# A change to a kernel

A Trainium2 kernel in raw Bass. Each change is traced through the code before it is run; then its result is given, and at the end why.

## The inputs

From the reference program:

~~~python
D_MODEL = 1024
BATCH = 1
SEQ = 256
DEPTH = 1
N_HEADS = 8
HEAD_DIM = 64
ATTN_WIDTH = N_HEADS * HEAD_DIM
ROPE_THETA = 10000.0
MOBA_BLOCK = 256
MOBA_TOPK = 3
Q_CHUNK = 64
SSM_GROUP_SIZE = 16
SSM_GROUPS = 32
SSM_WIDTH = SSM_GROUPS * SSM_GROUP_SIZE
SSM_STATE = 64
DT_MIN = 0.001
DT_MAX = 0.1
IN_WIDTH = SSM_WIDTH + 3 * ATTN_WIDTH + 2 * D_MODEL
N_EXPERTS = 32
TOP_K = 4
D_FF = D_MODEL
SWIGLU_ALPHA = 1.702
SWIGLU_LIMIT = 7.0
MOE_BLOCK = 128
NORM_EPS = 1e-6
NEG_INF = -1e30
DEPTH_2 = 4
N_MIXERS = 3
N_CONV_LAYERS = (DEPTH_2 + 2) // 3
N_POOL_LAYERS = (DEPTH_2 + 1) // 3
N_ATTN_LAYERS = DEPTH_2 // 3
CONV_WIDTH = 3
POOL_WINDOWS = (2, 4, 8, 16)
N_POOL_GROUPS = len(POOL_WINDOWS)
POOL_GROUP_CH = D_MODEL // N_POOL_GROUPS
HEAD_DIM_2 = 128
N_HEADS_2 = D_MODEL // (2 * HEAD_DIM_2)
Q_BLOCK = 128
NUM_BUCKETS = 32
MAX_DISTANCE = 128
D_FF_2 = ((8 * D_MODEL // 3 + 255) // 256) * 256
EPS = 1e-6
_drawn_inputs = setup_inputs
def setup_inputs(seed=0):
    out = dict(first_inputs(seed))
    for name, value in second_inputs(seed + 1).items():
        if name != "x":
            out[name + "_2"] = value
    return out
def setup_inputs(seed=0):
    import zlib
    import numpy as np
    out = dict(_drawn_inputs(seed))
    spreads = {}
    factors = {'ssm_lam_re': 8.0, 'b_gate': 8.0, 'b_up': 8.0, 'b_down': 8.0, 'lambda_k1_2': 8.0}
    for name, (base, spread) in spreads.items():
        noise = np.random.default_rng([zlib.crc32(name.encode()), seed]).standard_normal(out[name].shape)
        drawn = base * np.exp(spread * noise) if base else spread * noise
        out[name] = jnp.asarray(drawn.astype(out[name].dtype))
    for name, factor in factors.items():
        out[name] = (out[name] * factor).astype(out[name].dtype)
    return out
~~~

## The kernel

This version passes the check below. Parts that the changes do not touch are left out, as marked.

~~~python
from contextlib import ExitStack
import numpy as np
import concourse.bass as bass
from concourse import mybir
ALU = mybir.AluOpType
ACT = mybir.ActivationFunctionType
AX_X = mybir.AxisListType.X
F32 = mybir.dt.float32
F32R = mybir.dt.float32r
I32 = mybir.dt.int32
P = 128
T = 256
# ... lines 13 to 20 left out
E, TOPK, F = 32, 4, 1024
CAP = 64
HALF = 512
EXTRA = T * TOPK // CAP
BLOCKS = E + EXTRA + 1
# ... lines 26 to 33 left out
HEADS2, HD2 = 4, 128
# ... lines 35 to 39 left out
PIECE = 16 * P
SLOTS = 12
PRE_SLOTS = 8
RAW = 6
AHEAD = 4
EARLY = 1
EXPERT_PIECES = 12
# ... lines 47 to 49 left out
ARENA = 17300
# ... lines 51 to 53 left out
class Columns:
    def __init__(self):
        self.n, self.at = 0, {}
    def add(self, name, width):
        self.at[name] = (self.n, width)
        self.n += width
PAR = Columns()
for _name, _w in (("c", KC), ("ada_b", 6 * KC), ("norm_g", 4 * KC), ("lam_re", ST), ("lam_im", ST), ("log_dt", ST),
                  ("b_re", SC * P), ("b_im", SC * P), ("c_re", ST * 32), ("c_im", ST * 32), ("ssm_d", SC),
                  ("router_w", KC * E), ("router_b", E),
                  ("norm_g2", LAYERS * 4 * KC), ("conv_w", 2 * 3 * KC), ("pool_scale", KC), ("lambdas", 4),
                  ("subln", 2), ("rel_bias", HEADS2)):
    PAR.add(_name, _w)
CON = Columns()
for _name, _w in (("ident", P), ("ones", P), ("before", P), ("rotate", P), ("causal", P), ("flip", P),
                  ("inv_freq", 1), ("eps", 1), ("slot", CAP), ("block", BLOCKS),
# ... lines 70 to 86 left out
def constants():
    out = np.zeros((P, CON.n), np.float32)
    def put(name, value):
        at, w = CON.at[name]
        out[: value.shape[0], at:at + w] = value
# ... lines 92 to 105 left out
    put("eps", np.full((P, 1), EPS))
    put("slot", np.tile(np.arange(CAP), (P, 1)))
    put("block", np.tile(np.arange(BLOCKS), (P, 1)))
# ... lines 109 to 115 left out
        self.engine, self.sem, self.n, self.before = engine, sem, 0, 0
# ... lines 117 to 120 left out
ADA_FIRST = 4
ADA_GROUPS = 6 * D // 512
ADA_HEADS = 8
assert ADA_GROUPS == ADA_FIRST + ADA_HEADS
def order_ahead_of_experts():
    ada = [("w_ada", t) for t in range(2 * ADA_GROUPS)]
    order = ada[:2 * ADA_FIRST] + [("w_in", t) for t in range(8)]
    for n in range(HEADS):
        order.append(("w_in", 8 + n))
        if n < ADA_HEADS:
            order += ada[2 * (ADA_FIRST + n):2 * (ADA_FIRST + n) + 2]
    order += [("w_attn", 0), ("w_glu", 0), ("w_attn", 1), ("w_ssm", 0), ("w_ssm", 1)] + [("w_out", t) for t in range(4)]
    return order
PRE = order_ahead_of_experts()
FRONT_SPLITS = ("y_a", 0, 1, 2, "y_s", 3, 4, "h0", 5, "h1", 6)
N_PRE = len(PRE)
GATES_AT = 2 * ADA_FIRST + 8
ATTN_AT = GATES_AT + HEADS + 2 * ADA_HEADS
# ... lines 139 to 144 stand in the diff
FFN_HEAD, FFN_BODY, FFN_TRIPS, FFN_TAIL = 5, 6, (FC2 - 3) // 2, 4
LAYER_AT = [sum(MIXER_PIECES[:i]) + i * FFN_PIECES for i in range(LAYERS)]
N_LATE = sum(MIXER_PIECES) + LAYERS * FFN_PIECES
assert EXPERT_PIECES == SLOTS and FFN_BODY == RAW and EXPERT_PIECES == 2 * RAW and FFN_HEAD + FFN_BODY * FFN_TRIPS == FFN_PIECES - FFN_TAIL
MIXER_H, FFN_H = (0, 0, 3, 5), (1, 2, 4, 6)
REGIONS = ((0, 0), (0, 1), (1, 0), (1, 1))
BY_HALF = ((0, 0), (1, 0), (0, 1), (1, 1))
RESULTS = 2 * LAYERS + 1
def result_signals():
    table, n = [[("out_done", i + 1) for i in range(4)]], 4
    for layer in range(LAYERS):
        first, end = LAYER_AT[layer], LAYER_AT[layer] + MIXER_PIECES[layer]
        if layer == POOL_LAYER:
            table.append([("out_done", n + i + 1) for i in range(3)] + [("late_pieces_read", end)])
            n += 3
        else:
            table.append([("out_done", n + 1), ("late_pieces_read", end - 2), ("out_done", n + 2), ("late_pieces_read", end)])
# ... lines 162 to 170 left out
GAIN_ROW = [k + (k > POOL_RESULT) for k in range(RESULTS)]
GAIN_ROW[POOL_RESULT] += 1
POOL_ROW = POOL_RESULT
def gain_block(row):
    if row == 0:
        return 4 * LAYERS + 1
    if row == POOL_ROW:
        return 4 * LAYERS
    k = GAIN_ROW.index(row)
    return 4 * ((k - 1) // 2) + (1 if k % 2 else 3)
def late_fills(n):
    return n // RAW + 1
def build(nc, io):
    with ExitStack() as ctx:
        sems = {}
        def sem(name):
            if name not in sems:
                sems[name] = ctx.enter_context(nc.semaphore(name))
            return sems[name]
        def sb(name, shape, dt=F32):
            return ctx.enter_context(nc.sbuf_tensor(name, shape, dt))
        with nc.sbuf_tensor("ring", [P, SLOTS, PIECE], F32) as ring:
            pass
        ring_parts = sb("ring_parts", [P, SLOTS, PIECE], F32R)
        with nc.sbuf_tensor("x", [P, KC, T], F32) as x:
            pass
        x_parts = sb("x_parts", [P, KC * T], F32R)
# ... lines 198 to 218 stand in the diff
        subln = sb("subln", [P, 2])
        with nc.sbuf_tensor("arena", [P, ARENA], F32) as arena:
            pass
        arena_parts = sb("arena_parts", [P, ARENA], F32R)
        stats = sb("stats", [P, 16])
        line_dram = nc.dram_tensor("line_scratch", [HEADS2, 2 * T], F32, kind="Internal")
        gain_dram = nc.dram_tensor("gain_scratch", [(4 * LAYERS + 2) * KC, P], F32, kind="Internal")
        def shaped(v, dims):
            if len(dims) == 2:
                return v.rearrange("p (a b) -> p a b", b=dims[1])
            if len(dims) == 3:
                return v.rearrange("p (a b c) -> p a b c", b=dims[1], c=dims[2])
            return v
        def view(at, *dims):
            return shaped(arena[:, at:at + int(np.prod(dims))], dims)
        def parts(at, *dims):
            return shaped(arena_parts[:, at:at + int(np.prod(dims))], dims)
        def pa(name, *dims):
            at, w = PAR.at[name]
            return shaped(par[:, at:at + w], dims)
# ... lines 239 to 241 left out
        def across(v, n):
            return v.unsqueeze(2).broadcast_to([v.shape[0], v.shape[1], n])
        def along(v, n):
            return v.unsqueeze(1).broadcast_to([v.shape[0], n, v.shape[1]])
        mixed = view(0, KC, T)
        squares = view(2048, KC, T)
        ident, ones = co("ident"), co("ones")
        s_wre, s_wim, s_tmp, s_re = (view(n * 1024, 4, T) for n in range(4))
        s_im = view(16272, 4, T)
        u_s, q_a, k_a = view(4096, SC, T), view(5120, SC, T), view(6144, SC, T)
        v_a = view(7168, TT, HEADS * HD)
        y_s, y_a = view(8192, SC, T), view(9216, SC, T)
        gates = view(10240, 2 * KC, T)
        probs, probs_t = view(14336, 3 * P), view(14720, 3 * P)
        cos_t, sin_t, rope_t, rope_k = (view(15104 + n * T, T) for n in range(4))
        smx, sng, ssum, srec = (view(16128 + 2 * n, TT) for n in range(4))
        (ssm_dt, ssm_th, ssm_k, ssm_sa, ssm_ca, ssm_sin, ssm_cos, ssm_ar, ssm_r, lb_re, lb_im, f_re, f_im, ssm_den, ssm_a,
         ssm_b, pw_re, pw_im, pw_a, pw_b) = (view(10240 + n * ST, ST) for n in range(20))
        ssm_rad = view(16144, ST)
        ph_re = ring[:, 8:10, :].rearrange("p a (b t) -> p (a b) t", t=T)
        ph_im = ring[:, 10:12, :].rearrange("p a (b t) -> p (a b) t", t=T)
# ... lines 263 to 269 stand in the diff
        g_tok = view(12800, HALF)
        hg = view(8704, 4, 2, CAP)
        act_t = view(9216, 4, 2, CAP)
        sel_t = view(9728, T)
        wts_t = view(12288, T)
        act_e, e_s, e_u, e_g = (view(13312 + n * HALF, HALF) for n in range(4))
        sel = view(15360, TT, CAP)
        picked_r = parts(15488, P)
        sel_w = view(15616, TT, P)
        posm = view(16256, TT, E)
        wts = view(16320, TT, E)
        lg = view(16384, TT, E)
        msk = view(16448, TT, E)
        eqm = view(16512, TT, E)
        cum = view(16576, TT, E)
        top = view(16640, TT, 8)
        nv1, need, wsum_t, wrec = (view(16656 + 2 * n, TT) for n in range(4))
        cnt, extra, start, end_, exc = (view(16664 + n * E, E) for n in range(5))
        owner = view(16824, BLOCKS)
        ahead = view(16824 + BLOCKS, BLOCKS)
        ended = view(13312, BLOCKS, E)
        ada_parts = (ada_sum[:], diagonal[:].rearrange("p a i -> p (a i)"))
        spare = diagonal[:].rearrange("p a i -> p (a i)").rearrange("p (m t) -> p m t", t=T)
# ... lines 293 to 297 left out
        spread_t = lnv[:].rearrange("p (t i) -> p t i", i=P)
# ... lines 299 to 308 left out
        o_tok = view(12288, 2, TT, 2 * HD2)
        hank = view(14336, HEADS2, 384)
        p2 = (view(15872, 2, T), spare)
        p2a = view(16384, T)
        p2b = view(16640, T)
        p2t = (view(16896, TT, P), view(13312, TT, P))
        mx2, ng2, sm2 = (view(17152 + 4 * n, 2, 2) for n in range(3))
        rc2 = view(17164, 2)
        o_sum, o_ln, o_rstd = (view(17166 + 2 * n, TT) for n in range(3))
        f_g, f_s, f_u = (view(6144 + 512 * n, 2, T) for n in range(3))
        f_a = view(7680, 2, T)
        f_parts = tuple(parts(8192 + 1024 * n, 2, 2, T) for n in range(2))
        psum = ctx.enter_context(nc.psum_tensor("psum", [P, 8, 512], F32))
        def halves(b, n=1):
            return psum[:, b:b + n, :].rearrange("p a (m t) -> p (a m) t", t=T)
        y_a_parts = (parts(4096, SC, T), parts(5120, SC, T))
        y_s_parts = (parts(3072, SC, T), parts(8192, SC, T))
        h_parts = ((parts(12288, 4, T), parts(13312, 4, T)), (parts(10240, 4, T), parts(11264, 4, T)))
# ... lines 327 to 334 stand in the diff
        def low_part(engine, n):
            s = n % RAW
            return engine.tensor_tensor(ring_parts[:, s, :], ring[:, s, :], ring_parts[:, RAW + s, :], ALU.subtract)
        late = sem("late_pieces_read")
        def wide(half):
            return slice(HALF * half, HALF * half + HALF)
        def tok(t):
            return slice(P * t, P * t + P)
        def place_of(c):
            return 4 * (c // 4) + 2 * (c % 2) + (c % 4) // 2
        def side(half):
            return slice(CAP * half, CAP * half + CAP)
        def row(name, index):
            return io[name][bass.ds(index, 1), :, :].rearrange("a p n -> (a p) n")
        block = ctx.enter_context(nc.Block())
        @block.sync
        def _(sp):
            sp.dma_start(par[:], io["par"][:]).then_inc(sem("par_in"), 16)
            for n, (name, t) in enumerate(PRE):
                if n >= PRE_SLOTS:
                    sp.wait_ge(pieces, n + 1 - PRE_SLOTS)
                sp.dma_start(ring[:, n % PRE_SLOTS, :], io[name][t]).then_inc(full[n % PRE_SLOTS], 16)
                if n == 0:
                    sp.dma_start(x[:], io["x"][:]).then_inc(sem("x_in"), 16)
                    sp.dma_start(con[:], io["con"][:]).then_inc(sem("con_in"), 16)
                    sp.dma_start(pos_i[:], io["pos"][:]).then_inc(sem("pos_in"), 16)
            sp.wait_ge(sem("phases_read"), 1)
            last_use = [(i, i % PRE_SLOTS) for i in range(N_PRE - PRE_SLOTS, N_PRE)]
            last_use += [(ATTN_AT + 2 + i, PRE_SLOTS + i % 4) for i in (3, 4, 5, 6)]
# ... lines 364 to 375 stand in the diff
                if n < RAW:
                    sp.wait_ge(pieces, blocks * EXPERT_PIECES + (N_PRE + n + 1 - EXPERT_PIECES))
                else:
                    sp.wait_ge(late, n + 1 - RAW)
                sp.dma_start(ring[:, n % RAW, :], io[name][t]).then_inc(late_full[n % RAW], 16)
            for layer in range(LAYERS):
                n = LAYER_AT[layer]
                for t in range(MIXER_PIECES[layer]):
                    load_late(n + t, f"w_mix{layer}", t)
                n, t0 = n + MIXER_PIECES[layer], layer * FFN_PIECES
                for t in range(FFN_HEAD + FFN_BODY):
                    load_late(n + t, "w_ffn", t0 + t)
                with sp.Fori(1, FFN_TRIPS) as i:
                    for t in range(FFN_HEAD, FFN_HEAD + FFN_BODY):
                        sp.wait_ge(late, i * FFN_BODY + (n + t + 1 - RAW))
                        sp.dma_start(ring[:, (n + t) % RAW, :], row("w_ffn", i * FFN_BODY + (t0 + t))
                                     ).then_inc(late_full[(n + t) % RAW], 16)
                for t in range(FFN_PIECES - FFN_TAIL, FFN_PIECES):
                    load_late(n + t, "w_ffn", t0 + t)
            for i, (t, half) in enumerate(REGIONS):
                sp.wait_ge(sem("out_ready"), i + 1)
                cols = slice(4 * half, 4 * half + 4)
                sp.dma_start(io["out"][:, cols, tok(t)], x[:, cols, tok(t)]).then_inc(sem("out_written"), 16)
            sp.wait_ge(sem("out_written"), 4 * 16)
        @block.tensor
        def _(pe):
# ... lines 402 to 404 left out
            def blocks_of(slot):
                return ring[:, slot, :].rearrange("p (b c) -> p b c", c=P)
# ... lines 407 to 410 left out
            def slot_parts(n):
                return ring_parts[:, RAW + n % RAW, :], ring_parts[:, n % RAW, :]
            def norm_sums(b, chunks=range(KC)):
# ... lines 414 to 418 left out
                if c == KC - 1:
                    last.then_inc(sem("norm_sums"), 1)
                    at["norm"] += 1
            def next_slot():
                slot = at["piece"] % PRE_SLOTS
                pe.wait_ge(full[slot], 16 * (at["piece"] // PRE_SLOTS + 1))
# ... lines 425 to 427 left out
            norm_sums(6)
            pe.wait_ge(sem("lam2_ready"), 1)
            mm(psum[0:HEADS2, 5, 0:2 * T - 1], pa("rel_bias")[0:BUCKETS, :], co("bucket")[0:BUCKETS, :],
# ... lines 431 to 433 left out
            def conditioning(bank):
                for half in range(2):
                    slot = next_slot()
                    for k in range(4):
                        last = mm(psum[32 * k:32 * k + 32, bank, :], cond[:, 4 * half + k:4 * half + k + 1].broadcast_to([P, 32]),
                                  ring[:, slot, k * 512:(k + 1) * 512], start=half == 0, stop=half == 1,
                                  skip_group_check=True, tile_position=(0, 32 * k))
                    last.then_inc(pieces, 1)
# ... lines 442 to 451 left out
            def pair(src, ready=None):
# ... lines 453 to 464 left out
                last.then_inc(pieces, 1)
                at["pair"] += 1
            def ssm_in(part):
# ... lines 468 to 472 left out
                for m, w in enumerate((pa("b_re", SC, P), pa("b_im", SC, P))):
# ... lines 474 to 506 left out
            for half in range(2):
                slot = next_slot()
                for k in range(4 * half, 4 * half + 4):
                    for t in range(TT):
                        last = mm(psum[:, t, :], h[:, k, t * P:(t + 1) * P], ring[:, slot, (k % 4) * 512:(k % 4 + 1) * 512],
                                  start=k == 0, stop=k == KC - 1)
                last.then_inc(pieces, 1)
# ... lines 514 to 542 left out
            def gates_of(head):
# ... lines 544 to 549 left out
                last.then_inc(pieces, 1)
# ... lines 551 to 574 left out
            def quad(src, b):
# ... lines 576 to 580 left out
                last.then_inc(pieces, 1)
# ... lines 582 to 585 left out
            def split_quad(name, src, b, i):
# ... lines 587 to 593 left out
                last.then_inc(pieces, 1)
# ... lines 595 to 602 left out
            def end_pair(last):
                last.then_inc(pieces, 1)
# ... lines 605 to 628 left out
            for n in range(2):
# ... lines 630 to 633 left out
                norm_sums(6, (range(4), range(4, 6))[n])
            norm_sums(6, range(KC - 2, KC))
            norm_sums(7)
            def turn_x(t):
# ... lines 638 to 640 left out
                last.then_inc(sem("tokens_turned"), 1)
# ... lines 642 to 662 left out
            last.then_inc(sem("tokens_turned"), 1)
# ... lines 664 to 686 left out
            def expert_weights(n, expert):
                pe.wait_ge(full[n], expert * 16 + 16 * (fills_before[n] + 1))
                return ring[:, n, :]
            def hidden(which, expert):
                bank, at_ = 4 + which, 4 * which
                mm(psum[:, bank, :], picked_r, bias[:, which, :], start=True, stop=False, skip_group_check=True)
                for n in range(2):
                    w = [expert_weights(at_ + 2 * n + half, expert) for half in range(2)]
# ... lines 695 to 698 left out
                    last.then_inc(pieces, 2)
# ... lines 700 to 710 left out
            def down(b, expert):
                pe.wait_ge(sem("act_t_ready"), b + 1)
                for n in range(4):
# ... lines 714 to 720 left out
                    last.then_inc(pieces, 1)
# ... lines 722 to 741 left out
            turn(psum[0:KC, 7, 2 * P:3 * P], coef[:, 3, :], ident).then_inc(sem("tokens_turned"), 1)
# ... lines 743 to 751 left out
            for t in range(TT):
                for half in range(2):
                    last = mm(psum[:, 2 * t + half, :], wts_t[0:E, tok(t)], b_down[0:E, wide(half)],
# ... lines 755 to 760 left out
            pe.wait_ge(sem("tables"), 2)
            blocks = pe.value_load(nblk[0:1, 0:1], min_val=E, max_val=E + EXTRA)
            final = pe.value_load(nblk[0:1, 1:2], min_val=E - 1, max_val=E + EXTRA - 1)
            with pe.Fori(1, final) as b:
                expert = pe.value_load(etab[0:1, bass.ds(b, 1)], min_val=0, max_val=E - 1)
# ... lines 766 to 826 left out
            def two(pair_, *at_):
                return tuple(p[(slice(None),) + at_] for p in pair_)
# ... lines 829 to 875 left out
            def out_product(src, ready, first=KC - 2, between=None):
# ... lines 877 to 891 left out
                head, rest = range(0, first), range(first, KC)
# ... lines 893 to 901 left out
            def diff_attention(ready):
# ... lines 903 to 918 left out
                pe.wait_ge(sem("hankel_in"), 16 * HEADS2)
# ... lines 920 to 956 left out
                for n in range(HEADS2 * TT):
                    if n + 2 < HEADS2 * TT:
# ... lines 959 to 964 left out
                values(HEADS2 * TT - 1)
                turn_out(HEADS2 - 2)
                out_product(h2, (sem("o2_low"), 0), KC // 2, lambda: turn_out(HEADS2 - 1))
            def ffn(layer):
                n0 = at["late"]
                it = layer * FC2
                def hidden_pair(n, i, buf, more=0, first=False):
                    for half in range(2):
                        w = late_weights(n + half, more)
                        for k in range(KC):
                            if first and half == 0:
# ... lines 976 to 984 left out
                        if first and half == 0:
# ... lines 986 to 1000 left out
                hidden_pair(n0, it + 1, 0, first=True)
# ... lines 1002 to 1004 left out
                with pe.Fori(0, FFN_TRIPS) as i:
# ... lines 1006 to 1037 left out
        def _(act):
# ... lines 1039 to 1041 left out
            def rstd_of(b, dst=rstd):
                at["norm"] += 1
                act.wait_ge(sem("norm_sums"), at["norm"])
                if 1 < at["norm"] <= 4:
                    act.wait_ge(sem("rstd_used"), at["norm"] - 1)
                step(go(lnv[:], psum[:, b, 0:T], ACT.Ln, bias=co("eps"), scale=1.0 / D))
                go(dst[:], lnv[:], ACT.Exp, scale=-0.5).then_inc(sem("rstd_ready"), 1)
            def squares_of(src, waits=None):
                if at["norm"] >= 1:
                    act.wait_ge(sem("norm_sums"), at["norm"])
# ... lines 1052 to 1072 left out
            go(line[:, 0:2 * T - 1], psum[0:HEADS2, 5, 0:2 * T - 1], ACT.Copy).then_inc(sem("line_read"), 1)
            go(lam_e[:], psum[:, 7, 0:2], ACT.Exp).then_inc(sem("line_read"), 1)
            def conditioning_copy(n, bank, piece):
                act.wait_ge(pieces, piece + 2)
# ... lines 1077 to 1088 left out
            def pair_out(dst, piece, fn=ACT.Copy, scale=1.0, squared=None):
                act.wait_ge(pieces, piece + 1)
# ... lines 1091 to 1104 left out
            for t in range(TT):
                act.wait_ge(pieces, n)
# ... lines 1107 to 1122 left out
            def columns_out(head):
                if head >= 0:
                    act.wait_ge(sem("ada_summed"), ADA_FIRST + head + 1)
                    at_ = 4 * (ADA_FIRST + head)
                    go(ada[:].rearrange("p a c -> p (a c)")[:, at_:at_ + 4], psum[:, 1, 0:4], ACT.Copy).then_inc(sem("ada_read"), 1)
            for head in range(HEADS):
                softmax_exp(head)
                act.wait_ge(pieces, gates_at(head) + 1)
# ... lines 1131 to 1140 left out
            def piece_high(i):
                n = ATTN_AT + 2 + i
                act.wait_ge(full[n % PRE_SLOTS], 16 * (n // PRE_SLOTS + 1))
                if i >= 4:
                    act.wait_ge(pieces, n - 4 + 1)
# ... lines 1146 to 1151 left out
            for half in range(2):
                for which in range(2):
                    act.dma_start(bias_raw[side(half), which, :],
                                  io["bias"][:, which * F + half * HALF:which * F + (half + 1) * HALF]
# ... lines 1156 to 1160 left out
            act.wait_ge(pieces, ATTN_AT + 2)
# ... lines 1162 to 1175 left out
            act.wait_ge(sem("norm_sums"), at["norm"])
            for i in range(4):
                pair_out(mixed[:, 2 * i:2 * i + 2, :], n, scale=1.0 / 8, squared=squares[:, 2 * i:2 * i + 2, :])
                n += 1
                if i == 1:
                    act.wait_ge(sem("bias_in"), 4 * 16)
                    for at_ in (E, 3 * E):
                        go(high[at_:at_ + E], bias_raw[at_:at_ + E], ACT.Copy).then_inc(sem("bias_split"), 1)
                    for at_ in (0, 2 * E):
                        go(bias[at_:at_ + E], bias_raw[at_:at_ + E], ACT.Copy).then_inc(sem("bias_split"), 1)
                if i == 2:
                    act.wait_ge(sem("line_read"), 2)
                    act.dma_start(line_dram.ap()[:, 0:2 * T - 1], line[:, 0:2 * T - 1]).then_inc(sem("line_out"), 16)
# ... lines 1189 to 1195 left out
            def x_turned_out(t):
                act.wait_ge(sem("tokens_turned"), 2 * t + 1)
# ... lines 1198 to 1200 left out
            act.dma_start(b_down[0:E, :], io["bias"][0:E, 2 * F:3 * F]).then_inc(sem("b_down_in"), 16)
# ... lines 1202 to 1205 left out
            act.wait_ge(sem("tokens_turned"), 2)
# ... lines 1207 to 1215 left out
                go(g_tok, psum[:, 6, :], ACT.Copy).then_inc(sem("g_tok_ready"), 1)
            def turned_out(b):
                act.wait_ge(sem("g_turned"), b + 1)
                go(hg, psum[:, 6, :].rearrange("p (m h c) -> p m h c", h=2, c=CAP), ACT.Copy).then_inc(sem("hg_ready"), 1)
            act.preload_act_table_set("sigmoid_and_others")
            gathered_out(0)
            turned_out(0)
            def load_gain(row):
                if row >= RESULTS + 1:
                    return
                act.dma_start(gains[:, (row + 1) % 2, :], bass.AP(gain_dram, gain_block(row) * D, [[0, P], [1, D]])
                              ).then_inc(sem(f"gain_in{row % 2}"), 16)
            act.wait_ge(sem("tokens_turned"), 4)
            step(go(gains_t[:, 0:P], psum[:, 7, 0:P], ACT.Copy))
            step(go(gains_t[0:KC, P:3 * P], psum[0:KC, 7, P:3 * P], ACT.Copy))
            rows = 4 * LAYERS * KC
            act.dma_start(gain_dram.ap()[0:rows, :], gains_t[:, 0:P]).then_inc(sem("gain_out"), 16)
# ... lines 1233 to 1240 stand in the diff
                act.wait_ge(pieces, b * EXPERT_PIECES + (N_PRE + GATE_DONE))
                go(e_s, psum[:, 4, :], ACT.Sigmoid, scale=ALPHA).then_inc(sem("e_s_ready"), 1)
            def expert_turned(b):
                act.wait_ge(sem("act_turned"), b + 1)
                go(act_t, psum[:, 5, :].rearrange("p (m h c) -> p m h c", h=2, c=CAP), ACT.Copy
                   ).then_inc(sem("act_t_ready"), 1)
            def expert_result(b):
                act.wait_ge(pieces, b * EXPERT_PIECES + (N_PRE + EXPERT_PIECES))
                act.wait_ge(sem("scatter_done"), b + 1)
                go(y_tok, psum[:, 7, :], ACT.Copy).then_inc(sem("y_tok_ready"), 1)
            final = act.value_load(nblk[0:1, 1:2], min_val=E - 1, max_val=E + EXTRA - 1)
            with act.Fori(0, final) as b:
                expert_gate(b)
                gathered_out(b + 1)
                expert_turned(b)
                turned_out(b + 1)
                expert_result(b)
            g2 = pa("norm_g2", 4 * LAYERS, KC)
# ... lines 1259 to 1265 stand in the diff
                if n < RAW:
                    act.wait_ge(pieces, blocks * EXPERT_PIECES + (N_PRE + n + 1 - RAW))
# ... lines 1268 to 1273 stand in the diff
            for n in range(EARLY):
                late_first(n)
            expert_result(final)
            load_gain(1)
            at["result"] = at["x_norm"] = at["turned"] = 0
            def result_norm(bank, which=range(4)):
                k = at["result"]
                if 3 in which:
                    at["result"] += 1
                for i, (t, half) in enumerate(regions_of(k)):
                    if i not in which:
                        continue
                    name, count = RESULT_DONE[k][i]
                    act.wait_ge(sem(name), count)
                    go(unused, psum[:, bank + 2 * t + half, :], ACT.Square, accum_out=sum_sq[:, 2 * t + half:2 * t + half + 1]
                       ).then_inc(sem("result_squared"), 1)
                    act.wait_ge(sem("result_squared"), 4 * k + i + 1)
# ... lines 1291 to 1303 left out
            def next_gains():
                k = at["result"] - 1
                act.wait_ge(sem("mixed_ready"), 4 * k + 4)
                load_gain(GAIN_ROW[k] + 2)
                if k == POOL_RESULT:
                    load_gain(GAIN_ROW[k] + 1)
            def next_input(scales, bank, spread):
# ... lines 1311 to 1330 left out
                go(rstd_x[:], psum[:, spread, 0:T], ACT.Copy).then_inc(sem("rstd_x_ready"), 1)
            result_norm(0)
            for layer in range(LAYERS):
# ... lines 1334 to 1368 left out
                else:
# ... lines 1370 to 1401 left out
                    for i in range(HEADS2 * TT):
                        if i + 1 < HEADS2 * TT:
# ... lines 1404 to 1414 left out
                    head_high(HEADS2 - 3)
                    head_norm(HEADS2 - 1)
                    head_high(HEADS2 - 2)
                    head_high(HEADS2 - 1)
# ... lines 1419 to 1426 left out
                elif layer == 1:
                    act.wait_ge(sem("line_out"), 16)
                    for head in range(HEADS2):
                        act.dma_start(hank[:, head, :], bass.AP(line_dram, head * 2 * T, [[1, P], [1, 3 * P]])
# ... lines 1431 to 1447 left out
                with act.Fori(0, FFN_TRIPS) as i:
# ... lines 1449 to 1459 left out
                    late_first(m + 1)
                else:
                    late_first(m)
                    gate_silu(it + FC2)
                    late_first(m + 1)
                    hidden_first(it + FC2, 0)
                late_first(m + 2)
                late_first(m + 3)
                act.preload_act_table_set("natural_log_exp_and_others")
                result_norm(0)
            for i, (t, half) in enumerate(REGIONS):
                cols = slice(4 * half, 4 * half + 4)
                act.wait_ge(sem("xt_turned"), 4 * at["turned"] + i + 1)
                go(x[:, cols, tok(t)], psum[:, 4 + 2 * t + half, :].rearrange("p (c i) -> p c i", i=P), ACT.Copy
                   ).then_inc(sem("out_ready"), 1)
        @block.gpsimd
        def _(pool):
            pool.wait_ge(sem("bias_split"), 2)
# ... lines 1478 to 1483 stand in the diff
            step = Chain(dve, sem("dve_steps"))
            at = {"norm": 0}
            def tt(out, a, b, op):
                return v.tensor_tensor(out, a, b, op)
            def ts(out, a, s1, s2, op0, op1=ALU.bypass):
                return v.tensor_scalar(out, a, s1, s2, op0, op1)
            def stt(out, a, s, b, op0, op1):
                return v.scalar_tensor_tensor(out=out, in0=a, scalar=s, in1=b, op0=op0, op1=op1)
            def sine_args(angle, sin_arg, cos_arg, tmp):
                step(ts(tmp, angle, 1.0 / (2 * PI), ROUND, ALU.mult, ALU.add))
                step(ts(tmp, tmp, ROUND, None, ALU.subtract))
                step(stt(sin_arg, tmp, -TWO_PI_HI, angle, ALU.mult, ALU.add))
                step(stt(sin_arg, tmp, -TWO_PI_LO, sin_arg, ALU.mult, ALU.add))
                step(ts(cos_arg, sin_arg, PI / 2, None, ALU.add))
                step(ts(tmp, cos_arg, PI, 2 * PI, ALU.is_gt, ALU.mult))
                step(tt(cos_arg, cos_arg, tmp, ALU.subtract))
                step(ts(sin_arg, sin_arg, PI_IN, -PI_IN, ALU.min, ALU.max))
                return ts(cos_arg, cos_arg, PI_IN, -PI_IN, ALU.min, ALU.max)
# ... lines 1502 to 1553 left out
            ada_b, first = pa("ada_b"), 4 * ADA_FIRST
            dve.wait_ge(sem("ada_summed"), ADA_FIRST)
            step(tt(ada_cols[:, 0:first], psum[:, 4, 0:first], ada_b[:, 0:first], ALU.add))
            g = pa("norm_g", 4, KC)
            step(stt(coef[:, 0, :], ada[:, 1, :], 1.0, g[:, 0, :], ALU.add, ALU.mult))
            def add_to_x(src, scales):
# ... lines 1560 to 1568 left out
                for c in range(KC):
                    last = stt(src[:, c, :], src[:, c, :], scales[:, c:c + 1], rstd[:], ALU.mult, ALU.mult)
# ... lines 1571 to 1579 left out
            def to_h(scales, ready, dst=None):
                at["norm"] += 1
                dve.wait_ge(sem("rstd_ready"), at["norm"])
                for c in range(KC):
                    stt(h[:, c, :] if dst is None else dst(c), x[:, c, :], scales[:, c:c + 1], rstd[:], ALU.mult, ALU.mult
# ... lines 1585 to 1712 left out
            def merge_attention(i):
                dve.wait_ge(pieces, ATTN_AT + 2 * i + 1)
# ... lines 1715 to 1726 left out
            for i in range(2):
                dve.wait_ge(pieces, ATTN_AT + 3 + i + 1)
# ... lines 1729 to 1735 left out
            step(tt(ada_cols[:, first:], ada_cols[:, first:], ada_b[:, first:], ALU.add))
# ... lines 1737 to 1784 left out
            v.tensor_copy(starts[:], start).then_inc(sem("tables"), 1)
            step(tt(ended, across(co("block"), E), along(end_, BLOCKS), ALU.is_ge))
            step(v.tensor_reduce(owner, ended, AX_X, ALU.add))
            step(tt(ended, ended, along(extra, BLOCKS), ALU.mult))
# ... lines 1789 to 1793 left out
            ts(nblk[:, 1:2], end_[:, E - 1:E], -1.0, None, ALU.add).then_inc(sem("tables"), 1)
            dve.wait_ge(sem("tables"), 2)
            dve.wait_ge(sem("line_read"), 2)
            ts(lam[:], lam_e[:, 0:1], lam_e[:, 1:2], LAMBDA_INIT, ALU.subtract, ALU.add)
            blocks = dve.value_load(nblk[0:1, 0:1], min_val=E, max_val=E + EXTRA)
            def expert_of(b):
                return dve.value_load(etab[0:1, bass.ds(b, 1)], min_val=0, max_val=E - 1)
            def select(b, e):
                for t in range(TT):
                    last = ts(sel[:, t, :], co("slot"), basetab[:, bass.ds(b, 1)], posm[:, t, bass.ds(e, 1)],
# ... lines 1804 to 1818 left out
            def expert_product(b):
                dve.wait_ge(pieces, b * EXPERT_PIECES + (N_PRE + UP_DONE))
# ... lines 1821 to 1828 left out
            final = dve.value_load(nblk[0:1, 1:2], min_val=E - 1, max_val=E + EXTRA - 1)
            with dve.Fori(0, final) as b:
                moe.before, moe.n = b * MOE_STEPS, 0
                e_next = expert_of(b + 1)
                weigh(b, bass.ds(expert_of(b), 1))
# ... lines 1834 to 1838 left out
                pick(bass.ds(e_next, 1))
# ... lines 1840 to 1855 left out
            def add_result(bank, which=range(4)):
                k = at["result"]
                row = GAIN_ROW[k]
# ... lines 1859 to 1862 left out
                for i, (t, half) in enumerate(regions_of(k)):
# ... lines 1864 to 1867 left out
                    if i == 0:
                        dve.wait_ge(sem(f"gain_in{row % 2}"), 16 * (row // 2 + 1))
                    tt(mix[:, t, wide(half)], src, gains[:, (row + 1) % 2, wide(half)], ALU.mult).then_inc(sem("mixed_ready"), 1)
# ... lines 1871 to 1895 left out
            for layer in range(LAYERS):
# ... lines 1897 to 1912 left out
                elif layer == 2:
                    next_input(g2[:, 4 * layer, :], 4)
                    factor()
                    for i in range(8):
                        late_second(n + i + AHEAD)
                        dve.wait_ge(late, n + i + 1)
                        stt((q2, k2)[i // 4][:, 2 * (i % 4):2 * (i % 4) + 2, :], halves(i % 2), HD2 ** -0.5 if i < 4 else 1.0,
                            along(rstd_x[:], 2), ALU.mult, ALU.mult).then_inc(sem("qk_read"), 1)
# ... lines 1921 to 1939 left out
                    for i in range(HEADS2 * TT):
                        if i + 1 < HEADS2 * TT:
# ... lines 1942 to 1954 left out
                    head_scale(HEADS2 - 2)
                    head_low(HEADS2 - 3)
                    head_scale(HEADS2 - 1)
                    head_low(HEADS2 - 2)
                    head_low(HEADS2 - 1)
# ... lines 1960 to 1963 left out
                else:
# ... lines 1965 to 1974 left out
                    for j in range(4):
                        for i in range(3):
# ... lines 1977 to 1985 left out
                            tt(stage[:, i, :, :], halves((3 * j + i) % 2), along(rstd_x[:], 2), ALU.mult
# ... lines 1987 to 2016 left out
                def gate_pair(count, i, buf):
                    dve.wait_ge(late, count)
                    tt(f_g, halves(4 + buf), along(rstd_x[:], 2), ALU.mult).then_inc(sem("f_g_ready"), 1)
                def up_pair(count, i, buf):
                    dve.wait_ge(late, count)
                    tt(f_u, halves(6 + buf), along(rstd_x[:], 2), ALU.mult).then_inc(sem("f_u_ready"), 1)
# ... lines 2023 to 2029 left out
                for i in range(2):
                    late_second(n + AHEAD + 2 * i)
                    gate_pair(n + 2 * i + 1, it + 1 + i, i)
                    late_second(n + AHEAD + 2 * i + 1)
                    up_pair(n + 2 * i + 2, it + 1 + i, i)
                    if i:
                        late_second(n + AHEAD + 4)
                    hidden_second(it + 1 + i, i)
                p = n + FFN_HEAD
                with dve.Fori(0, FFN_TRIPS) as i:
                    for buf in range(2):
                        late_second(p + AHEAD + 3 * buf, i)
                        gate_pair(i * FFN_BODY + (p + 3 * buf + 1), i * 2 + (it + 3 + buf), buf)
                        late_second(p + AHEAD + 3 * buf + 1, i)
                        up_pair(i * FFN_BODY + (p + 3 * buf + 2), i * 2 + (it + 3 + buf), buf)
                        late_second(p + AHEAD + 3 * buf + 2, i)
                        hidden_second(i * 2 + (it + 3 + buf), buf)
                p = n + FFN_PIECES
                if layer == POOL_LAYER - 1:
                    gate_pair(p - FFN_TAIL + 1, it + FC2, 0)
                    dve.wait_ge(late_full[p % RAW], 16 * late_fills(p))
                    dve.wait_ge(sem(f"gain_in{POOL_ROW % 2}"), 16 * (POOL_ROW // 2 + 1))
                    raw = ring[:, p % RAW, :].rearrange("p (a k c) -> p a k c", k=2, c=P)
                    scale = gains[:, (POOL_ROW + 1) % 2, :].rearrange("p (a c) -> p a c", c=P)
                    tt(raw, raw, scale.unsqueeze(2).broadcast_to([P, KC, 2, P]), ALU.mult).then_inc(sem("pool_scaled"), 1)
                    up_pair(p - FFN_TAIL + 2, it + FC2, 0)
                    late_second(p)
                    hidden_second(it + FC2, 0)
                    late_second(p + 1)
                else:
                    late_second(p)
                    gate_pair(p - FFN_TAIL + 1, it + FC2, 0)
                    late_second(p + 1)
                    up_pair(p - FFN_TAIL + 2, it + FC2, 0)
                    hidden_second(it + FC2, 0)
                late_second(p + 2)
                if layer != POOL_LAYER - 1:
                    late_second(p + 3)
            add_result(0)
def pieces_by_column(w):
    k, n = w.shape
    b = w.reshape(k // P, P, n // P, P).transpose(2, 0, 1, 3).reshape(-1, 16, P, P)
    return b.transpose(0, 2, 1, 3).reshape(-1, P, PIECE)
def pieces_by_row(w):
    k, n = w.shape
    b = w.reshape(k // P, P, n // P, P).transpose(0, 2, 1, 3).reshape(-1, 16, P, P)
    return b.transpose(0, 2, 1, 3).reshape(-1, P, PIECE)
def chunks(v):
    v = v.reshape(*v.shape[:-1], -1, P)
# ... lines 2079 to 2083 left out
def kernel(**inputs):
# ... lines 2085 to 2088 left out
    par = np.zeros((P, PAR.n), np.float32)
    def put(name, value):
        at, w = PAR.at[name]
        par[: value.shape[0], at:at + w] = value.reshape(value.shape[0], w)
# ... lines 2093 to 2098 left out
    for name in ("b_re", "b_im"):
# ... lines 2100 to 2113 left out
    arrays["bias"] = np.tile(np.concatenate([a[n][0] for n in ("b_gate", "b_up", "b_down")], 1), (2, 1))
# ... lines 2115 to 2120 left out
    arrays["par"] = par
# ... lines 2122 to 2125 left out
    arrays["w_ada"] = a["ada_w"][0].reshape(2, 4, P, ADA_GROUPS, 512).transpose(3, 0, 2, 1, 4).reshape(-1, P, PIECE)
# ... lines 2127 to 2132 left out
    w_exp = np.empty((E, EXPERT_PIECES, P, PIECE), np.float32)
    for name, at in (("w_gate", GATE_AT), ("w_up", UP_AT)):
        w = a[name][0].reshape(E, 2, 4, P, 2, HALF).transpose(4, 0, 1, 3, 2, 5).reshape(2, E, 2, P, PIECE)
        for half in range(2):
            w_exp[:, at[half]:at[half] + 2] = w[half]
    w_exp[:, DOWN_AT:] = a["w_down"][0].reshape(E, 4, 2, P, D).transpose(0, 1, 3, 2, 4).reshape(E, 4, P, PIECE)
    arrays["w_exp"] = w_exp.reshape(E * EXPERT_PIECES, P, PIECE)
    for layer in range(LAYERS):
        if layer == 1:
            w = a["pool_w_2"][0].reshape(4, 2, P, 2, P).transpose(2, 0, 3, 1, 4).reshape(1, P, PIECE)
# ... lines 2143 to 2146 left out
        else:
            conv = a["conv_w_in_2"][layer // 3]
            b, c, hx = (pieces_by_column(conv[:, i * D:(i + 1) * D]) for i in range(3))
            w = np.concatenate([np.stack([c, hx, b], 1).reshape(12, P, PIECE), pieces_by_column(a["conv_w_out_2"][layer // 3])])
# ... lines 2151 to 2155 left out
    w_ffn = np.empty((LAYERS, FFN_PIECES, P, PIECE), np.float32)
# ... lines 2157 to 2159 left out
        for n, (which, i) in enumerate(order):
            w_ffn[layer, n] = three[which][i]
    arrays["w_ffn"] = w_ffn.reshape(LAYERS * FFN_PIECES, P, PIECE)
# ... lines 2163 to 2165 left out
    for name, v in arrays.items():
        io[name] = nc.dram_tensor("in_" + name, v.shape, mybir.dt.from_np(v.dtype), kind="ExternalInput").ap()
# ... lines 2168 to 2171 left out
~~~

## The check

Each version is built for the chip and then run in the instruction-level simulator with its race detector on. The run must end, and the outputs must be finite and agree with the reference within bounds. A version can fail by a data race, a semaphore race, a deadlock, NaN or inf, wrong values, a read of memory that it has not written, or a refusal by the build. The simulator fills memory that was never written with NaN and refuses most reads of bytes that still belong to an earlier tile.

## Change 1, to the kernel above

~~~diff
--- before.py
+++ after.py
@@ -139,6 +139,7 @@
 def gates_at(head):
     return GATES_AT + head + 2 * min(head, ADA_HEADS)
 GATE_AT, UP_AT, DOWN_AT = (0, 4), (2, 6), 8
+STAGED = 6
 EXPERT_ORDER = (0, 4, 1, 5, 2, 6, 3, 7, 8, 9, 10, 11)
 GATE_DONE, UP_DONE = 4, 8
 MIXER_PIECES = (16, 1, 16, 16)
@@ -198,21 +199,23 @@
         h = sb("h", [P, KC, T])
         par = sb("par", [P, PAR.n])
         con = sb("con", [P, CON.n])
+        with nc.sbuf_tensor("front_rows", [P, PIECE], F32) as front_rows:
+            pass
         pos_i = sb("pos_i", [P, T], I32)
+        diagonal = sb("diagonal", [P, 4, P])
+        rstd = sb("rstd", [P, T])
+        rstd_x = sb("rstd_x", [P, T])
+        lnv = sb("lnv", [P, T])
+        line = sb("line", [HEADS2, 2 * T])
         ada = sb("ada", [P, 6, KC])
         cond_e = sb("cond_e", [P, KC])
         cond = sb("cond", [P, KC])
-        diagonal = sb("diagonal", [P, 4, P])
         ada_sum = sb("ada_sum", [P, 4 * P])
         coef = sb("coef", [P, 4, KC])
-        rstd = sb("rstd", [P, T])
-        rstd_x = sb("rstd_x", [P, T])
-        lnv = sb("lnv", [P, T])
         etab = sb("etab", [P, BLOCKS], I32)
         basetab = sb("basetab", [P, BLOCKS])
         starts = sb("starts", [P, E], I32)
         nblk = sb("nblk", [P, 2], I32)
-        line = sb("line", [HEADS2, 2 * T])
         lam2 = sb("lam2", [P, 2])
         lam_e = sb("lam_e", [P, 2])
         lam = sb("lam", [P, 1])
@@ -263,7 +266,7 @@
         bias_raw = view(14336, 2, HALF)
         bias = parts(4096, 2, HALF)
         strips = view(15104, T)
-        b_down = view(2 * F, F)
+        b_down = view(3 * F, F)
         high = parts(8192, 2, HALF)
         h_tok = view(6144, TT, D)
         y_tok = view(8192, HALF)
@@ -327,8 +330,17 @@
         def front_piece(i):
             slot = (ATTN_AT + 2 + i) % PRE_SLOTS
             return ring_parts[:, PRE_SLOTS + i % 4, :], ring_parts[:, slot, :], ring[:, slot, :]
+        ssm_at = PAR.at["b_re"][0]
+        staging = ((par[:, ssm_at:ssm_at + PIECE],),
+                   (view(10240, PIECE),),
+                   (view(5120, PIECE // 2), view(2048, PIECE // 2)),
+                   (x[:].rearrange("p k t -> p (k t)"),),
+                   (h[:].rearrange("p k t -> p (k t)"),),
+                   (front_rows[:],))
+        staged_in = [sem(f"staged_in{s}") for s in range(STAGED)]
         full = [sem(f"weights_in{s}") for s in range(SLOTS)]
-        late_full = [sem(f"late_weights_in{s}") for s in range(RAW)]
+        late_full = staged_in
+        staged_total = [16 * 2 * (E - 1) * len(buffers) for buffers in staging]
         pieces = sem("pieces_read")
         late_high, late_low = sem("late_weights_high"), sem("late_weights_low")
         fills_before = [sum(n % PRE_SLOTS == s for n in range(N_PRE)) for s in range(SLOTS)]
@@ -364,12 +376,31 @@
             for i, n in sorted(last_use):
                 sp.wait_ge(pieces, i + 1)
                 sp.dma_start(ring[:, n, :], io["w_exp"][EXPERT_ORDER[n]]).then_inc(full[n], 16)
-            sp.wait_ge(sem("tables"), 1)
-            with sp.Fori(1, E) as e:
-                first = sp.value_load(starts[0:1, bass.ds(e, 1)], min_val=1, max_val=BLOCKS)
-                for n in range(EXPERT_PIECES):
-                    sp.wait_ge(pieces, first * EXPERT_PIECES + (N_PRE + n + 1 - EXPERT_PIECES))
-                    sp.dma_start(ring[:, n, :], row("w_exp", e * EXPERT_PIECES + EXPERT_ORDER[n])).then_inc(full[n], 16)
+            def stage_piece(e, n):
+                at_ = 0
+                for part in staging[n % STAGED]:
+                    width = part.shape[1]
+                    sp.dma_start(part, row("w_exp", e * EXPERT_PIECES + EXPERT_ORDER[n])[:, at_:at_ + width]
+                                 ).then_inc(staged_in[n % STAGED], 16)
+                    at_ += width
+            stage_piece(1, 0)
+            stage_piece(1, 1)
+            sp.wait_ge(sem("norm_sums"), 3)
+            stage_piece(1, 2)
+            sp.wait_ge(sem("tokens_turned"), 3)
+            sp.wait_ge(sem("line_out"), 16)
+            for n in range(3, STAGED):
+                stage_piece(1, n)
+            with sp.Fori(1, E - 1) as e:
+                for n in range(STAGED):
+                    sp.wait_ge(full[n], e * 16 + 16 * (fills_before[n] + 1))
+                    stage_piece(e, n + STAGED)
+                for n in range(STAGED):
+                    sp.wait_ge(full[n + STAGED], e * 16 + 16 * (fills_before[n + STAGED] + 1))
+                    stage_piece(e + 1, n)
+            for n in range(STAGED):
+                sp.wait_ge(full[n], (E - 1) * 16 + 16 * (fills_before[n] + 1))
+                stage_piece(E - 1, n + STAGED)
             sp.wait_ge(sem("tables"), 2)
             blocks = sp.value_load(nblk[0:1, 0:1], min_val=E, max_val=E + EXTRA)
             def load_late(n, name, t):
@@ -1233,8 +1264,6 @@
             for i in range(2):
                 act.dma_start(gain_dram.ap()[rows + i * KC:rows + (i + 1) * KC, :], gains_t[0:KC, (i + 1) * P:(i + 2) * P]
                               ).then_inc(sem("gain_out"), 16)
-            act.wait_ge(sem("gain_out"), 3 * 16)
-            load_gain(0)
             act.wait_ge(sem("tables"), 2)
             blocks = act.value_load(nblk[0:1, 0:1], min_val=E, max_val=E + EXTRA)
             def expert_gate(b):
@@ -1259,7 +1288,8 @@
             def late_first(n, i=None):
                 if n >= N_LATE:
                     return
-                s, arrived, read = n % RAW, 16 * late_fills(n), n + 1 - RAW
+                s, read = n % RAW, n + 1 - RAW
+                arrived = staged_total[s] + 16 * late_fills(n)
                 if n == LAYER_AT[POOL_LAYER]:
                     act.wait_ge(sem("pool_scaled"), 1)
                 act.wait_ge(late_full[s], arrived if i is None else i * 16 + arrived)
@@ -1268,6 +1298,8 @@
                 else:
                     act.wait_ge(late, read if i is None else i * FFN_BODY + read)
                 go(ring_parts[:, RAW + s, :], ring[:, s, :], ACT.Copy).then_inc(late_high, 1)
+            act.wait_ge(sem("gain_out"), 3 * 16)
+            load_gain(0)
             expert_gate(final)
             expert_turned(final)
             act.preload_act_table_set("natural_log_exp_and_others")
@@ -1478,6 +1510,18 @@
             for at_ in (E, 3 * E):
                 nc.gpsimd.tensor_tensor(bias[at_:at_ + E], bias_raw[at_:at_ + E], high[at_:at_ + E], ALU.subtract
                                         ).then_inc(sem("bias_ready"), 1)
+            pool.wait_ge(sem("tables"), 1)
+            with pool.Fori(1, E) as e:
+                first = pool.value_load(starts[0:1, bass.ds(e, 1)], min_val=1, max_val=BLOCKS)
+                for n in range(EXPERT_PIECES):
+                    buffers = staging[n % STAGED]
+                    pool.wait_ge(staged_in[n % STAGED], e * (32 * len(buffers)) - (16 * len(buffers) if n < STAGED else 0))
+                    pool.wait_ge(pieces, first * EXPERT_PIECES + (N_PRE + n + 1 - EXPERT_PIECES))
+                    at_ = 0
+                    for part in buffers:
+                        width = part.shape[1]
+                        nc.gpsimd.tensor_copy(ring[:, n, at_:at_ + width], part).then_inc(full[n], 16 * width // PIECE)
+                        at_ += width
         @block.vector
         def _(dve):
             v = nc.vector
~~~

### Trace

1. Hunks in order.
 - Constant `STAGED = 6`.
 - Allocation: `front_rows` [P, 2048] is opened and closed, so the allocations after it take its bytes; `diagonal`, `rstd`, `rstd_x`, `lnv`, `line` move next to `pos_i`.
 - `b_down` moves from arena 2048 to arena 3072.
 - `staging` names six buffers. `staged_in` holds six semaphores, `late_full = staged_in`, and `staged_total` is their count after the experts.
 - SP stages pieces instead of loading `ring`.
 - ACT loses the early `load_gain(0)`.
 - `late_first` gets `arrived = staged_total[s] + 16 * late_fills(n)`.
 - `load_gain(0)` returns after the block loop.
 - Pool copies staged pieces to `ring` and increments `full[n]`.

2. Allocation. In columns, `pos_i` 256 + `diagonal` 512 + `rstd` 256 + `rstd_x` 256 + `lnv` 256 + `line` 512 = 2048 = `PIECE`. `front_rows` covers exactly these six, so `ada`, `cond` and `coef` are untouched, and net growth is nothing. Slot 0 of `staging` starts at `b_re`: `b_re` 512, `b_im` 512, then `c_re` and `c_im` at 16*32 = 512 each, again 2048. `ssm_d` and `router_w` stay clear.

3. Are the staged buffers idle when SP first writes them? Slots 0 and 1 follow the `last_use` loop, whose last wait is `pieces` >= N_PRE. The SSM products and the gate merges feed `w_glu`, `w_ssm` and `w_out` pieces, so they precede it. Slot 2 takes 5120..6144 and 2048..3072; the second lies in `squares`, and SP waits `norm_sums` 3, the sum `norm_sums(7)`. Slots 3 to 5 wait for `tokens_turned` 3, the point at which `x_turned_out(1)` also proceeds, so `x` has been transposed. The outgoing `line` DMA is covered by `line_out` 16. Some readers of `h` and `lnv` are in omitted lines; no fault is shown there.

4. Staging counts, slot 0. SP issues (1,0), then for e = 1: `full[0]` >= 16 + 16*(fills+1), (1,6), then after `full[6]`, (2,0). Pool for e = 1 waits `e * 32 - 16` = 16 for n = 0 and 32 for n = 6. At e = 15 they are 464 and 480. SP's loop ends at e = 30 with (31,0), and its tail issues (31,6); Pool's last waits are 976 and 992. `staged_total[0]` = 16*2*31 = 992. Agreed.

5. Slot 2 has two DMAs on one semaphore. The Trainium skill's DMA page warns that partial completions of two DMAs can mix. Is a wait placed between them? For e = 1 Pool waits 64 - 32 = 32, the total of both, and the next pair is issued only after `full[2]` shows both copies done. Each wait is for everything issued, so no mixture can satisfy it early.

6. Ring side. Pool increments `full[n]` by 16, or 8 + 8 for the halves, so PE's `expert * 16 + 16 * (fills_before[n] + 1)` keeps its meaning. Pool waits `pieces` >= first*12 + N_PRE + n + 1 - 12 before overwriting, the same bound as the removed SP load. `starts` is guarded by `tables` 1, now on Pool. The copy is F32 SBUF to SBUF, legal on GpSimd, with no PSUM operand. Completion means that data has landed in SBUF.

7. Can this cycle? For e = 1, Pool n = 0 needs stage (1,0) and block consumption; SP's (1,6) needs that copy; Pool n = 6 needs (1,6); SP's (2,0) needs the n = 6 copy. SP never needs a later Pool step for an earlier stage. That `blocks` has minimum E fits at least one block for every expert. No cycle is seen.

8. `b_down` and gains. `b_down` at 3072..4096 is below `bias` at 4096 and above slot 2's half at 2048..3072. The declaration of `gains` is left out. The removed `load_gain(0)` writes `gains[:, 1, :]`; the move puts it behind the block loop, thus behind PE's pre-loop reads of `b_down`. `load_gain(1)` still follows `expert_result(final)`, whose `pieces` wait implies all staged pieces were copied and read. Row 0 still arrives before `add_result`, which waits for `gain_in0`. Nothing printed breaks.

9. Late phase. SP's `load_late` increments `late_full[n % RAW]`, which now starts at 992 for one-buffer slots and 1984 for slot 2. ACT accounts for it: `arrived = staged_total[s] + 16 * late_fills(n)`. For n = 0 that is 992 + 16, so ACT cannot run before the late DMA. Is ACT the only reader of these semaphores?

10. It is not. DVE, at `layer == POOL_LAYER - 1`, has `dve.wait_ge(late_full[p % RAW], 16 * late_fills(p))`, followed by `raw = ring[:, p % RAW, :]...` and an in-place `tt(raw, raw, scale..., ALU.mult)`. No hunk changes this. D_FF_2 = 2816 gives 22 chunks of 128, taken as FC2 = 11 pairs, three pieces each, so FFN_PIECES = 33: this agrees with 5 + 6*4 = 33 - 4. Thus p = 16 + 33 = 49, slot 1, `late_fills(49)` = 9, threshold 144. The semaphore already holds 992 from staging. The needed value is 992 + 144 = 1136. The wait is always met.

11. Does another wait close it? SP issues the DMA for p = 49 after `late` >= p + 1 - 6 = 44. DVE has passed `gate_pair(p - FFN_TAIL + 1, ...)`, which waits `late` >= 46, so the DMA may have been issued, but `late` counts PE's reads of earlier pieces, not arrival of this one. The remaining wait, `gain_in`, covers another tensor. ACT cannot supply the order, because for this piece `late_first` first waits `pool_scaled` 1, which the DVE multiply increments. So the DMA's write of `ring[:, 1, :]` and DVE's read and write of the same bytes have nothing between them. The Trainium skill's DMA page says only the full completion increment means the data has landed.

12. Kind of failure. The ACT wait afterwards needs 1136 and is reached, so there is no hang. The stale threshold leaves conflicting accesses to one ring slot unordered on every schedule; wrong pool weights are a possible further effect, if the multiply precedes the arrival.

13. Weighing. The staging handshake, the shared buffers and the moved gain load hold as far as printed. The DVE wait of step 10 was left at the old base of a semaphore that now carries 992 counts more. The forecast is a data race in SBUF between the SP load of the pool weights and the DVE scaling; a semaphore race report or wrong values are less likely forms.

Verdict before the run: it fails with a data race (chance of passing: 4 in 100).

### Result

The version failed with a semaphore race.

~~~text
SemaphoreRace: SP (I-334) increments semaphore 100:staged_in0 from 992 to 1008 and is not ordered after Pool (I-9375)'s wait for it >= 992, which can be met by SP (I-307) (incremented it to 992) and also by this update: on hardware the wait may pass after either.
~~~

## Trying a fix

SP's first late load, piece 0, raises `staged_in0` from 992 to 1008. The 992 is Pool's last threshold there: `e * 32` at e = 31, n = 6. Before that load SP waits `pieces` only for `blocks * EXPERT_PIECES + N_PRE - 11`, the first piece of the last block. That does not show that Pool has passed its wait for expert 31's slot 6. Issuing the stage (31,6) does not show it either. The line `late_full = staged_in` made the late increments reach that wait. SP must first see Pool's copy behind it, which `full[n + STAGED]` reports, for all six semaphores. Waiting there keeps the sharing that the change introduced. The same line left DVE's `late_full[p % RAW]` threshold at 144, already met by 992; it needs `staged_total` too, as step 10 found.

~~~diff
--- before.py
+++ after.py
@@ -406,4 +406,5 @@
             def load_late(n, name, t):
                 if n < RAW:
+                    sp.wait_ge(full[n + STAGED], (E - 1) * 16 + 16 * (fills_before[n + STAGED] + 1))
                     sp.wait_ge(pieces, blocks * EXPERT_PIECES + (N_PRE + n + 1 - EXPERT_PIECES))
                 else:
@@ -2092,5 +2093,5 @@
                 if layer == POOL_LAYER - 1:
                     gate_pair(p - FFN_TAIL + 1, it + FC2, 0)
-                    dve.wait_ge(late_full[p % RAW], 16 * late_fills(p))
+                    dve.wait_ge(late_full[p % RAW], staged_total[p % RAW] + 16 * late_fills(p))
                     dve.wait_ge(sem(f"gain_in{POOL_ROW % 2}"), 16 * (POOL_ROW // 2 + 1))
                     raw = ring[:, p % RAW, :].rearrange("p (a k c) -> p a k c", k=2, c=P)
~~~

Each first late increment now follows Pool's final copy from the same staging slot, hence Pool's final wait. For slot 2, `full[8]` needs both half copies. Pool needs only earlier PE reads and stages already issued, so the added wait closes no cycle. DVE now waits for 1136, the true arrival count of p = 49. The remaining risk is a use of `late_full` or of a staging buffer in left-out lines, hidden by the first message. Chance of passing: 80 in 100.

The patched version passed the check.

The run confirms that the patched version passes the check; it was not run on a chip. The patch cures the fault and keeps the shared semaphores. Each of the first six late loads now also waits for Pool's last copy from its staging buffer. The DVE hunk corrects a threshold that the arithmetic shows to be stale, but no run tested either hunk alone.

## Why change 1 failed

The rule behind the message: an increment that could meet a wait must be ordered after that wait, or after the increments that the wait counts. Before the change `late_full` had semaphores of its own, on which the weight loads of the expert phase never counted. The Trainium skill's DMA page supports harm on a chip: two DMAs in flight on one semaphore can together pass a wait before the first has landed, so Pool could copy stale expert weights.

The trace in hindsight. What step 9 says of ACT holds. It asked whether ACT is the only reader of these semaphores, and step 10 rightly named DVE but stopped there. Pool's `pool.wait_ge(staged_in[n % STAGED], ...)` is a reader too, under the other name. Step 5's "Each wait is for everything issued" holds inside staging only: for slot 2, SP could issue late piece 2 while Pool still waited for 1984. Comparing `load_late`'s `pieces` guard with Pool's last wait would have shown the gap.

Steps 10 to 12 found a second, separate fault, the DVE threshold, and their arithmetic holds. Step 13's statement that the staging handshake holds as far as printed was false, since its last wait was open to the late loads. That handover comes before any layer runs, much earlier in the program than the DVE wait that step 13 ranked first. What the checker would say of the DVE wait alone was not run.

To carry over. When a change lets a second DMA stream reuse a semaphore, correct every later threshold for the new base, and check that the second stream's first increment on each semaphore is ordered after the last wait of the first stream, or after the increments that this wait counts.
